# A change to a kernel

A Trainium2 kernel in raw Bass. Each change is traced through the code before it is run; then its result is given, and at the end why.

## The inputs

From the reference program:

~~~python
D_MODEL = 1024
BATCH = 1
SEQ = 128
DEPTH = 2
DEC_BATCH = 1
DEC_SEQ = 256
PAST_LEN = 128
GRID_W = 64
N_ATTN_LAYERS = (DEPTH + 1) // 2
N_FOURIER_LAYERS = DEPTH // 2
HEAD_DIM = 64
ATTN_WIDTH = D_MODEL // 2
N_HEADS = ATTN_WIDTH // HEAD_DIM
N_KV_HEADS = N_HEADS // 4
KV_GROUPS = N_HEADS // N_KV_HEADS
KV_WIDTH = N_KV_HEADS * HEAD_DIM
WINDOW = 128
Q_BLOCK = 128
POOL_WINDOWS = (2, 4, 8, 16)
POOL_GROUPS = len(POOL_WINDOWS)
POOL_WIDTH = D_MODEL // 2
POOL_GROUP_DIM = POOL_WIDTH // POOL_GROUPS
MIX_IN_A = ATTN_WIDTH + 2 * KV_WIDTH + POOL_WIDTH
MIX_OUT_A = ATTN_WIDTH + POOL_WIDTH
FOURIER_GROUPS = 4
FOURIER_WIDTH = D_MODEL
FOURIER_GROUP_DIM = FOURIER_WIDTH // FOURIER_GROUPS
N_EXPERT_GROUPS = 4
EXPERTS_PER_GROUP = 4
N_EXPERTS = N_EXPERT_GROUPS * EXPERTS_PER_GROUP
TOP_K = 2
D_EXPERT = D_MODEL // 2
ROPE_THETA = 10000.0
EPS = 1e-6
NEG = -1e30
kernel_name = "hybrid_dit_window_pool_fourier_hmoe_step"
~~~

The reference program's inputs, by name, type and shape:

~~~text
x_prompt: float32 [1, 128, 1024]
x_sample: float32 [1, 256, 1024]
cache_k: float32 [1, 1, 128, 2, 64]
cache_v: float32 [1, 1, 128, 2, 64]
c: float32 [1, 1024]
c_ctx: float32 [1024]
ada_w: float32 [2, 1024, 6144]
ada_b: float32 [2, 6144]
norm_mix: float32 [2, 1024]
norm_ffn: float32 [2, 1024]
a_w_in: float32 [1, 1024, 1280]
a_q_norm: float32 [1, 64]
a_k_norm: float32 [1, 64]
a_sink: float32 [1, 8]
pool_w: float32 [1, 4, 128, 128]
pool_scale: float32 [1, 512]
a_w_out: float32 [1, 1024, 1024]
f_w_in: float32 [1, 1024, 1024]
f_w_out: float32 [1, 1024, 1024]
router_g_w: float32 [2, 1024, 4]
router_g_b: float32 [2, 4]
router_e_w: float32 [2, 1024, 16]
router_e_b: float32 [2, 16]
moe_w1: float32 [2, 16, 1024, 512]
moe_w3: float32 [2, 16, 1024, 512]
moe_w2: float32 [2, 16, 512, 1024]
~~~

## The kernel

This version passes the check below. Parts that the changes do not touch are left out, as marked.

~~~python
from contextlib import ExitStack
import concourse.bass as bass
from concourse import mybir
import numpy as np
F32 = mybir.dt.float32
F32R = mybir.dt.float32r
BF16 = mybir.dt.bfloat16
I32 = mybir.dt.int32
ALU = mybir.AluOpType
ACT = mybir.ActivationFunctionType
AX = mybir.AxisListType
P = 128
D = 1024
KT = D // P
L = 2
SEQ = 128
DEC = 256
TOK = SEQ + DEC
NT = TOK // P
# ... lines 20 to 30 left out
NE = 16
NG = 4
# ... lines 33 to 36 left out
FD = D // FG
HALF = 512
BLK = 64
PAIRS = 2 * TOK
NPAIR = NE // 2
QUAD = 4 * BLK
HIGH_SPLIT = 768
NQUAD = NE // 4
END_PARTS = [(0, HALF), (HALF, HALF + HALF // 2), (HALF + HALF // 2, D)]
NOV = (PAIRS - NE) // BLK
NTHR = -(-TOK // BLK) - 1
# ... lines 48 to 52 left out
SLOT = KT * HALF
ADA_C = 6 * D // HALF
# ... lines 55 to 61 left out
def constant_columns():
# ... lines 63 to 72 left out
    rows = {
        "iota": np.arange(QUAD),
        "desc": np.tile(np.arange(EPG, 0, -1), NG),
        "limit": BLK * np.arange(1, NTHR + 1),
        "tri": (np.arange(NE)[None, :] < np.arange(NE)[:, None]).astype(float).ravel(),
        "jrow": np.arange(NOV),
        "first": BLK * np.arange(NE),
        "shift": BLK * NE - BLK - BLK * np.arange(NE),
# ... lines 81 to 84 left out
def attention_columns():
# ... lines 86 to 90 left out
    for n, pos in enumerate((tok // GRID_W, tok % GRID_W)):
# ... lines 92 to 158 left out
        before = None
# ... lines 160 to 182 left out
def plan():
# ... lines 184 to 203 left out
    def project(l):
        for hh in range(2):
            for i in range(NT):
                t.add(("out", l, hh, i), "dve")
                if (hh, i) == (1, 1):
# ... lines 209 to 366 left out
def build(nc, x_prompt, x_sample, cache_k, cache_v, ada_w,
# ... lines 368 to 397 left out
    with ctx:
# ... lines 399 to 413 left out
        x = sb("x", [P, NT, D])
        h = sb("h", [P, NT, D])
        T = sb("T", [P, KT, TOK])
        Z = sb("Z", [P, 7424])
        gate_b = sb("gate_b", [P, 2, D])
        special = sb("special", [P, max(N_ATT, N_FOUR)])
        cst = sb("cst", [P, N_CONST])
        before_bf, ones_bf = (sb(f"{k}_bf", [P, P], BF16)[:, :] for k in ("before", "ones"))
        Ms = sb("Ms", [P, NT + 1, NE], BF16)
        ada_row = sb("ada_row", [P, 2, HALF])
# ... lines 424 to 438 left out
        stat = sb("stat", [P, 2, NT])
        first_squares = sb("first_squares", [P, 2, NT])
# ... lines 441 to 453 left out
        zeros = Z[:, at - P - HALF:at]
# ... lines 455 to 488 left out
        aT = zone(FC * 2 * BLK).rearrange("p (k s) -> p k s", k=FC)
# ... lines 490 to 493 left out
        zone(D - HIGH_SPLIT)
        S1 = special[:, 0:NT * QUAD].rearrange("p (t s) -> p t s", t=NT)
        assert at <= 7424
        h_low = sb_over("h_low", [P, NT, D], F32R, "h")
        high_in = NT * QUAD
        assert high_in + 2 * D + HIGH_SPLIT <= N_ATT
        h_high = [sb_over(f"h_high{t}", [P, D], F32R, "special", high_in + t * D) for t in range(2)]
        h_high.append(sb_over("h_high2", [P, HIGH_SPLIT], F32R, "special", high_in + 2 * D))
        h_high.append(sb_over("h_high3", [P, D - HIGH_SPLIT], F32R, "Z", high_at))
# ... lines 503 to 507 left out
        def high_pieces(t, hh):
            cuts = [HALF * hh, HALF * (hh + 1)]
# ... lines 510 to 514 left out
        scratch = special[:, 0:D]
# ... lines 516 to 548 left out
        ys = sb_over("ys", [P, 2, D], F32R, "T")
        Cs = sb_over("Cs", [P, 2, TOK], F32R, "T", 2 * D)
        wg = sb_over("wg", [P, D], F32, "T", D)
        row_weight = sb("row_weight", [P, 2, 2])
        gate_row = sb_over("gate_row", [P, 2, HALF], F32R, "ada_row")
# ... lines 554 to 565 left out
        banks = [ctx.enter_context(nc.psum_tensor(f"bank{i}", [P, HALF], F32)) for i in range(8)]
# ... lines 567 to 614 left out
        steps = ("sel_ready",
# ... lines 616 to 627 left out
                 "gated_out",
                 "down_high",
                 "down_out",
                 "back_full",
                 "back_out")
        pairs = [{k: sem(f"{k}_{l}") for k in steps} for l in range(L)]
        overs = [{k: sem(f"over_{k}_{l}") for k in steps + ("weights", "done")} for l in range(L)]
# ... lines 635 to 639 left out
        def in_halves(n):
# ... lines 641 to 643 left out
            return NS <= 6 * p + m < 3 * 6 or p == NPAIR - 1
        def late_count(n):
            return 16 * sum(in_halves(i) for i in range(n % NS, n + 1, NS))
        def last_use(n, half=1):
            if expert_item(n):
                l, p, m = expert_item(n)
                if m < 4:
                    return pairs[l]["up_full" if half else "up_half"], 2 * p + m // 2 + 1
                return pairs[l]["down_full"], 2 * p + half + 1 + (p == NPAIR - 1 and half)
# ... lines 653 to 655 left out
            for c, m in enumerate(N_WIN):
# ... lines 657 to 676 left out
        def store_tokens(e, i, a, b, backs):
            e.wait_ge(pairs[L - 1]["back_out"], (NPAIR - 1) * 2 * NT + backs)
# ... lines 679 to 681 left out
        def _(sp):
# ... lines 683 to 718 left out
            for n, src in enumerate(before0):
# ... lines 720 to 724 left out
            for l in range(L):
                n0, s, o = n_exp[l], pairs[l], overs[l]
                if l == 1:
                    for n, src in enumerate(before1):
# ... lines 729 to 750 left out
                for j in range(3 * 6, 6 * (NPAIR - 1)):
# ... lines 752 to 754 left out
                with sp.If(blocks > 0):
                    with sp.Fori(0, NOV) as j:
                        with sp.If(j < blocks):
                            sp.wait_ge(s["down_full"], 2 * (NPAIR - 1))
                            sp.wait_ge(o["done"], j + 1)
                            ex = sp.value_load(plan_i[0:1, bass.ds(j, 1)], min_val=0, max_val=NE - 1)
                            for m, w in enumerate((moe_w1, moe_w3, moe_w2)):
                                sp.dma_start(ring[:, m, :], w[l, bass.ds(ex, 1), :, :].rearrange("a p n -> p (a n)"))\
                                  .then_inc(o["weights"], 16)
                sp.wait_ge(o["done"], blocks + 1)
                p = NPAIR - 1
# ... lines 766 to 774 left out
            for i in range(NT):
                store_tokens(sp, i, 0, HALF, i + 1)
            for i in (0, 2):
                store_tokens(sp, i, HALF, D, 2 * NT + i + 1)
# ... lines 779 to 789 left out
        def _(act):
# ... lines 791 to 793 left out
            def rms(s, t):
# ... lines 795 to 798 left out
                act.activation(h[:, t, :], x[:, t, :], ACT.Square, accum_out=stat[:, 0, t:t + 1])
                act.drain()
                act.activation(stat[:, 1, t:t + 1], stat[:, 0, t:t + 1], ACT.Sqrt, scale=1.0 / D, bias=con("eps"))\
                   .then_inc(rms_ready, 1)
            def ada_product(n):
# ... lines 804 to 812 left out
                emptied_inc(act.activation(ada_row[:, n % 2, :], b[:, :], ACT.Copy))
            def ada_read(n):
                l, cc = ADA[n]
                if cc in GATE_CHUNKS:
# ... lines 817 to 819 left out
                    for k in range(2):
                        b = stage_bank(("gate", n, k), act)
                        emptied_inc(act.activation(gate_b[:, k, HALF * (cc % 2):HALF * (cc % 2 + 1)], b[:, :], ACT.Copy))
# ... lines 823 to 837 left out
            def first_affine(j, t):
# ... lines 839 to 846 left out
                if j % 2:
                    stage_bank(key, act)
                    emptied_inc(act.drain())
# ... lines 850 to 859 left out
            def high_part(l, i):
                for hh in range(2):
                    key = ("tokens", l, i, hh)
                    act.wait_ge(full, turn[key][1])
                    for a, e in high_pieces(i, hh):
                        last = act.activation(high(i, a, e), banks[turn[key][0]][:, a - HALF * hh:e - HALF * hh], ACT.Copy)
                    last.then_inc(h_high_out, 1)
            def exps(i, half):
# ... lines 868 to 870 left out
                for n in range(4):
                    pr = heads(i, 4 * half + n, 4 * half + n + 1)[:, 0, 0:w]
                    act.activation(pr, pr, ACT.Exp, bias=nmx[:, n:n + 1], accum_out=den[:, n:n + 1])
                act.activation(es, es, ACT.Exp).then_inc(p_exp, 1)
            def turned(i, half):
                w = SEQ if i == 0 else TOK
                for n in range(4 * half, 4 * half + 4):
                    b = stage_bank(("PT", i, n), act)
                    if NH * i + n >= 4:
                        act.wait_ge(pv_done, (NH * i + n) // 2 - 1)
                    emptied_inc(act.activation(PT[:, n % 4, 0:w], b[:, 0:w], ACT.Copy))
            def z_copy(cc, i):
                if turn[("z", cc, i)][2] == "act":
                    b = stage_bank(("z", cc, i), act)
                    w, a = W_IN_COLS[cc], sum(W_IN_COLS[:cc])
                    emptied_inc(act.activation(z[:, i, a:a + w], b[:, 0:w], ACT.Copy))
            act.wait_ge(small_in, loads[small_in])
            act.activation(rows_silu[:, :], rows[:, :], ACT.Silu).then_inc(cond_rows, 1)
            rms(0, 0)
            ada_product(0)
            rms(0, 1)
            rms(0, 2)
            first_affine(0, 1)
            for j in range(1, 4):
                ada_product(j)
                first_affine(j, 1)
            for cc in range(2):
                for i in range(NT):
                    z_copy(cc, i)
            act.wait_ge(dve_emptied, turn[("z", 1, 2)][3])
            act.wait_ge(act_emptied, turn[("z", 1, 1)][3])
            act.activation(sq[:, :, :], z[:, :, 0:QKW], ACT.Square).then_inc(qk_squares, 1)
            act.wait_ge(qk_sums, 1)
            act.activation(rsq, ssq, ACT.Sqrt, scale=1.0 / HD, bias=con("eps")).then_inc(qk_rms_ready, 1)
            for i in range(NT):
                z_copy(2, i)
            ada_product(4)
            for g in range(NPG + 1):
                if g < NPG:
                    b = stage_bank(("pool", g), act)
                    if g >= 2:
                        act.wait_ge(full, turn[("pooled", g - 2)][1])
                    emptied_inc(act.activation(pooled[:, g % 2, :], b[:, 0:TOK], ACT.Copy))
                if g > 0:
                    b = stage_bank(("pooled", g - 1), act)
                    emptied_inc(act.activation(T[:, 4 + g - 1, :], b[:, 0:TOK], ACT.Identity,
                                               scale=colv[:, R_PS + g - 1:R_PS + g]))
            ada_product(5)
            ada_read(4)
            ada_product(6)
            ada_read(5)
            b = stage_bank("kT", act)
            emptied_inc(act.activation(kT, b[:, 0:TOK + PAST], ACT.Copy))
            for cc in range(NH // 2):
                b = stage_bank(("qT", cc), act)
                emptied_inc(act.activation(qT[:, cc, :], b[:, 0:TOK], ACT.Copy))
            exps(0, 0)
            ada_product(7)
            exps(0, 1)
            ada_product(8)
            ada_product(9)
            turned(0, 0)
            exps(1, 0)
            ada_product(10)
            turned(0, 1)
            exps(1, 1)
            ada(11, 13)
            turned(1, 0)
            exps(2, 0)
            ada_product(13)
            ada(14, 16)
            turned(1, 1)
            exps(2, 1)
            ada_product(16)
            turned(2, 0)
            ada_product(17)
            turned(2, 1)
            def moe(l):
                def silu(s, p):
                    act.wait_ge(s["up_full"], 2 * p + 1)
                    act.activation(sil, psA[:, :], ACT.Silu).then_inc(s["silu_out"], 1)
                def comb_copy(s, p, b, w):
                    act.wait_ge(s["comb_full"], p + 1)
                    for k, (a, e) in enumerate(((0, SEQ), (SEQ, TOK))):
                        act.activation(weighted_rows[0:w, a:e], psK[0][0:w, a:e], ACT.Copy, accum_out=row_weight[0:w, b, k:k + 1])
                    act.activation(Cs[0:w, b, :], psK[0][0:w, 0:TOK], ACT.Sign).then_inc(s["comb_out"], 1)
# ... lines 957 to 966 stand in the diff
                    hidden_cols(s, p)
                s, o = pairs[l], overs[l]
                for step in range(4):
                    act.wait_ge(s["gathered"], step + 1)
                    act.activation(xT[:, 0, 2 * step:2 * step + 2, :], psX[step % 2][:, :].rearrange("p (k s) -> p k s", k=2),
                                   ACT.Copy).then_inc(s["x_cols"], 1)
                for p in range(NPAIR - 1):
                    pair(s, p, p % 2)
                    down_high(s, p, 2 * BLK)
                act.wait_ge(plan_ready, l + 1)
                blocks = act.value_load(plan_i[0:1, NOV:NOV + 1], min_val=0, max_val=NOV)
                with act.If(blocks > 0):
                    with act.Fori(0, NOV) as j:
                        with act.If(j < blocks):
                            act.wait_ge(o["up_full"], 2 * j + 1)
                            act.activation(sil, psA[:, :], ACT.Silu).then_inc(o["silu_out"], 1)
                            comb_copy(o, j, 0, BLK)
# ... lines 984 to 1002 stand in the diff
                    affine(2, 0)
                    affine(2, 1)
                    ada_product(21)
                    affine(2, 2)
                    ada_read(20)
                    ada_read(21)
                    for g in range(FG):
                        b = stage_bank(("uT", 2 * g + 1), act)
                        emptied_inc(act.activation(uT[:, 2 * g + 1, :], b[:, 0:TOK], ACT.Copy))
                    for g in range(FG):
                        for i in range(NT):
                            if turn[("v", i, g)][2] == "act":
                                b = stage_bank(("v", i, g), act)
                                emptied_inc(act.activation(v[:, i, g, :], b[:, 0:VW], ACT.Copy))
                    middle = banks[turn["fM"][0]]
                    def middle_out(g):
                        act.wait_ge(dve_emptied, turn[("fT", 2 * g)][3])
                        for half, row, _ in times(middle[32 * g:32 * g + 1, :], T[0:1, 2 * g + 1, :]):
                            last = act.activation(row, half, ACT.Copy)
                        last.then_inc(middle_out_done, 1)
                    for g in range(FG):
                        b = stage_bank(("fT", 2 * g + 1), act)
                        emptied_inc(act.activation(uT[:, 2 * g + 1, 0:CTX_T + LAT_T], b[:, 0:CTX_T + LAT_T], ACT.Copy))
                        if g > 0:
                            middle_out(g - 1)
                    stage_bank("fM", act)
                    middle_out(FG - 1)
                    emptied_inc(act.drain())
                norm_ffn_act(l)
                high_part(l, 1)
                act.wait_ge(params_in, loads[params_in])
                b = stage_bank(("logits", l), act)
                emptied_inc(act.activation(lrow, b[:, 0:TOK], ACT.Identity, bias=router_b[:, l:l + 1]))
                high_part(l, 2)
                n = LAST_GATE[l]
                act.wait_ge(g_shifted, 2 * l + 2)
                act.activation(eg, dg, ACT.Exp)
                act.activation(ee, de, ACT.Exp).then_inc(g_exp, 1)
                ada_product(n + 1)
                ada_read(n)
                ada_read(n + 1)
                if l == 0:
                    ada_product(20)
                moe(l)
                if l == 0:
                    act.wait_ge(sums_ready, 1)
                    act.dma_start(special[:, 0:N_FOUR], four_const).then_inc(special_in, 16)
            store_tokens(act, 1, HALF, D, 2 * NT + 2)
        @block.vector
        def _(dve):
            def settle():
                dve.drain()
            def emptied_inc(ins):
                ins.then_inc(dve_emptied, 1)
            def bc(ap, *shape):
                return ap.to_broadcast([P, *shape])
            def norm(s, t):
                dve.wait_ge(rms_ready, NT * s + t + 1)
                dve.reciprocal(stat[:, 0, t:t + 1], stat[:, 1, t:t + 1])
                settle()
                dve.tensor_scalar(h[:, t, :], x[:, t, :], stat[:, 0, t:t + 1], None, ALU.mult).then_inc(normed, 1)
            def affine(s, t):
                l, f = s // 2, s % 2
                b = stage_bank(("norm", s, t, 1), dve)
                c = min(t, 1)
                for k in range(4):
                    last = dve.tensor_scalar(T[:, 4 + k, t * P:(t + 1) * P], b[:, k * P:(k + 1) * P],
                                             mcol[:, l, f, 4 + k, 1, c:c + 1], mcol[:, l, f, 4 + k, 0, c:c + 1],
                                             ALU.mult, ALU.add)
                emptied_inc(last)
            def first_affine(j, t):
                key = ("norm", 0, t, j // 2)
                dve.wait_ge(full, turn[key][1])
                c = min(t, 1)
                for k in (2 * j, 2 * j + 1):
                    last = dve.tensor_scalar(T[:, k, t * P:(t + 1) * P], banks[turn[key][0]][:, k % 4 * P:(k % 4 + 1) * P],
                                             mcol[:, 0, 0, k, 1, c:c + 1], mcol[:, 0, 0, k, 0, c:c + 1], ALU.mult, ALU.add)
                last.then_inc(first_cols["dve"], 1)
                if j % 2:
                    stage_bank(key, dve)
                    emptied_inc(dve.drain())
# ... lines 1084 to 1108 left out
            def low_part(l, i):
                for hh in range(2):
                    dve.wait_ge(h_high_out, 2 * NT * l + 2 * i + hh + 1)
                    b = stage_bank(("tokens", l, i, hh), dve)
                    for a, e in high_pieces(i, hh):
                        last = dve.tensor_tensor(h_low[:, i, a:e], b[:, a - HALF * hh:e - HALF * hh], high(i, a, e), ALU.subtract)
                    emptied_inc(last)
            def gated_add(l):
                dve.wait_ge(act_emptied, turn[("gate", MIX_GATE[l] + 1, 1)][3])
                for hh in range(2):
                    for i in range(NT):
                        b = stage_bank(("out", l, hh, i), dve)
                        cs = slice(HALF * hh, HALF * (hh + 1))
                        n = NT * hh + i
                        gated = scratch[:, HALF * (n % 2):HALF * (n % 2 + 1)]
# ... lines 1124 to 1126 left out
                        if hh == 1:
# ... lines 1128 to 1161 left out
            def route(l):
                low_part(l, 1)
                b = stage_bank(("router", l), dve)
                parts = b[:, 0:TOK].rearrange("p (t q n) -> p t n q", t=NT, q=4)[:, :, 0:NG + NE, :]
                emptied_inc(dve.tensor_reduce(lg, parts, AX.X, ALU.add))
# ... lines 1167 to 1208 left out
                dve.tensor_scalar(ge, rank, float(BLK), float(BLK * NE), ALU.is_ge, ALU.mult)
# ... lines 1210 to 1216 left out
                one_hot(pairs[l], QUAD)
# ... lines 1218 to 1236 left out
                dve.scalar_tensor_tensor(off, ovb, float(BLK), con("shift"), ALU.mult, ALU.add)
# ... lines 1238 to 1240 left out
                dve.tensor_scalar(off, off, -float(BLK * NE), 1.0 / (BLK * NE), ALU.add, ALU.mult)
# ... lines 1242 to 1255 left out
                weighted(pairs[l], QUAD)
            def moe(l):
# ... lines 1258 to 1266 left out
                def weights_and_gates(s, p, b, w):
                    dve.wait_ge(s["comb_out"], p + 1)
                    dve.tensor_scalar(wg[0:w, :], gate_b[0:w, 0, :], row_weight[0:w, b, 0:1], None, ALU.mult)
                    settle()
                    dve.scalar_tensor_tensor(wg[0:w, :], gate_b[0:w, 1, :], row_weight[0:w, b, 1:2], wg[0:w, :],
                                             ALU.mult, ALU.add)
                    settle()
                def gated_part(s, p, w, n, a, e):
                    dve.wait_ge(s["down_full"], 2 * p + n + 1)
                    dve.tensor_tensor(wg[0:w, a:e], end_banks[n][0:w, 0:e - a], wg[0:w, a:e], ALU.mult)\
                       .then_inc(s["gated_out"], 1)
                def low_part_of(s, p, w, n, a, e):
                    dve.wait_ge(s["down_high"], 2 * p + n + 1)
                    dve.tensor_tensor(ys[0:w, 1, a:e], wg[0:w, a:e], ys[0:w, 0, a:e], ALU.subtract).then_inc(s["down_out"], 1)
                def down_parts(s, p, w):
                    for hh in range(2):
                        gated_part(s, p, w, hh, HALF * hh, HALF * (hh + 1))
                    settle()
                    for hh in range(2):
                        low_part_of(s, p, w, hh, HALF * hh, HALF * (hh + 1))
                def add_back(s, p, out):
                    for n in range(2 * NT):
                        dve.wait_ge(s["back_full"], p * (2 * NT) + (n + 1))
                        a = x[:, n // 2, HALF * (n % 2):HALF * (n % 2 + 1)]
                        dve.tensor_tensor(a, a, out[n][:, :], ALU.add).then_inc(s["back_out"], 1)
                    settle()
                def last_back(n, i):
                    a, e = END_PARTS[n]
                    j = NT * n + i
                    dve.wait_ge(s["back_full"], (NPAIR - 1) * 2 * NT + j + 1)
                    dve.tensor_tensor(x[:, i, a:e], x[:, i, a:e], psB_end[j][:, 0:e - a], ALU.add)\
                       .then_inc(s["back_out"], 1)
                def end_part(op, n):
                    op(s, NPAIR - 1, 2 * BLK, n, *END_PARTS[n])
                def pair(s, p, b):
                    q, half = p // 2, p % 2
                    if 0 < p < NPAIR - 1:
                        down_parts(s, p - 1, 2 * BLK)
# ... lines 1305 to 1314 left out
                    weights_and_gates(s, p, b, 2 * BLK)
# ... lines 1316 to 1318 left out
                s, o = pairs[l], overs[l]
                dve.sem_inc(o["done"], 1)
                dve.wait_ge(s["gathered"], 4)
                dve.wait_ge(act_emptied, turn[("gate", LAST_GATE[l] + 1, 1)][3])
                for p in range(NPAIR - 1):
                    pair(s, p, p % 2)
                down_parts(s, NPAIR - 2, 2 * BLK)
                dve.wait_ge(plan_ready, l + 1)
                blocks = dve.value_load(plan_i[0:1, NOV:NOV + 1], min_val=0, max_val=NOV)
                with dve.If(blocks > 0):
                    add_back(o, 0, 3 * psK)
                    with dve.Fori(0, NOV) as j:
                        with dve.If(j < blocks):
                            one_hot(o, BLK)
                            settle()
                            weighted(o, BLK)
                            dve.wait_ge(o["gathered"], j + 1)
                            dve.tensor_copy(xT[:, 0, :, 0:BLK], psX[0][:, :].rearrange("p (k s) -> p k s", k=KT))\
# ... lines 1337 to 1340 left out
                            weights_and_gates(o, j, 0, BLK)
                            down_parts(o, j, BLK)
                            add_back(o, j + 1, 3 * psK)
                            dve.drain().then_inc(o["done"], 1)
                    dve.memset(Cs[:, 0, :].bitcast(F32), 0.0)
                dve.drain().then_inc(sums_ready, 1)
                pair(s, NPAIR - 1, 1)
# ... lines 1348 to 1372 left out
            for k, r in enumerate((R_CCTX, R_C)):
# ... lines 1374 to 1395 left out
            dve.tensor_copy(before_bf, con("before"))
# ... lines 1397 to 1522 left out
            for g in range(FG):
                b = stage_bank(("fT", 2 * g), dve)
                dve.wait_ge(act_emptied, turn[("fT", 2 * g + 1)][3])
                for f, ops in enumerate(((ALU.subtract, ALU.add), (ALU.add, ALU.subtract))):
# ... lines 1527 to 1534 left out
        def _(pe):
# ... lines 1536 to 1543 left out
            def item(n, w=HALF):
# ... lines 1545 to 1600 left out
            def project(l, n0):
                for hh in range(2):
                    w = item(n0 + hh)
                    for i in range(NT):
                        b = begin(("out", l, hh, i))
                        if l == 0 and hh == 0:
                            done_by(("oT", i), ("pooled", NPG - 1))
                        for k in range(KT):
                            if l == 1 and (hh, i) == (0, 0):
# ... lines 1610 to 1615 left out
                        if (hh, i) == (1, 1):
# ... lines 1617 to 1621 left out
            def tokens(l, t):
                normed_cols(2 * l + 1, t)
                for hh in range(2):
                    tokens_half(l, t, hh)
            def tokens_half(l, t, hh):
                b = begin(("tokens", l, t, hh))
                for q in range(4):
                    last = pe.transpose(b[:, q * P:(q + 1) * P], T[:, 4 * hh + q, t * P:(t + 1) * P], ident)
# ... lines 1630 to 1674 left out
            def moe(l):
                s, o = pairs[l], overs[l]
# ... lines 1677 to 1721 left out
                def up_part(out, b, s0, ws, k0, k1):
                    for k in range(k0, k1):
                        for u, w in enumerate(ws):
                            last = pe.matmul(out[BLK * u:BLK * (u + 1), :], xT[:, b, k, s0 + BLK * u:s0 + BLK * (u + 1)],
# ... lines 1726 to 1735 left out
                def down_columns(w2, k, a, e):
                    if (a, e) == (HALF, D):
                        return w2[:, FC * a:FC * e].rearrange("p (c k n) -> p c k n", c=2, k=FC)[:, :, k, :]
                    return w2[:, FC * a:FC * e].rearrange("p (k n) -> p k n", k=FC)[:, k, :]
                def down(k, n, ws, a, e):
                    for u, w2 in enumerate(ws):
                        out = end_banks[n][BLK * u:BLK * (u + 1), 0:e - a]
                        if (a, e) == (HALF, D):
                            out = out.rearrange("p (c n) -> p c n", c=2)
                        last = pe.matmul(out, aT[:, k, BLK * u:BLK * (u + 1)],
                                         down_columns(w2, k, a, e), start=(k == 0), stop=(k == FC - 1), skip_group_check=True)
                    return last
                def back_columns(s, t, a, e, b, w, bank):
                    for part in range(2):
                        last = pe.matmul(bank[:, 0:e - a], Cs[0:w, b, t * P:(t + 1) * P], ys[0:w, part, a:e],
                                         start=(part == 0), stop=(part == 1))
                    last.then_inc(s["back_full"], 1)
                def back(s, n, b, w, bank):
                    hh = n % 2
                    back_columns(s, n // 2, HALF * hh, HALF * (hh + 1), b, w, bank)
                def pair(p):
                    q, half, b = p // 2, p % 2, p % 2
                    first, last, late = p == 0, p == NPAIR - 1, p >= NPAIR - 2
# ... lines 1759 to 1800 left out
                    def backs(n0, n1):
                        for n in range(n0, n1):
# ... lines 1803 to 1811 left out
                            if n == 5:
                                pe.wait_ge(s["back_out"], added + 1)
                            back(s, n, 1 - b, 2 * BLK, psB[n])
# ... lines 1815 to 1818 left out
                    s0 = 2 * BLK * half
# ... lines 1820 to 1825 left out
                    if p >= 2:
                        pe.wait_ge(s["back_out"], added)
                    combine_rows(s, s0, 2 * BLK)
# ... lines 1829 to 1843 left out
                    else:
                        backs(2, 2 * NT)
                        pe.wait_ge(s["gated_out"], 2 * p)
                    pe.wait_ge(s["act_cols"], p + 1)
                    ws = slots(4)
                    def last_backs(n):
                        pe.wait_ge(s["down_out"], 2 * p + n + 1)
                        for t in range(NT):
                            j = NT * n + t
                            if j > 6:
                                pe.wait_ge(s["back_out"], (NPAIR - 1) * 2 * NT + j - 6)
                            back_columns(s, t, *END_PARTS[n], 1, 2 * BLK, psB_end[j])
                    arrive(4, 0)
                    for k in range(FC):
                        done = down(k, 0, ws, 0, HALF)
                    done.then_inc(s["down_full"], 1)
                    arrive(4, 1)
                    if not last:
                        for k in range(FC):
                            done = down(k, 1, ws, HALF, D)
                        done.then_inc(s["down_full"], 1)
                        return
                    pe.wait_ge(s["comb_out"], NPAIR)
                    for k in range(FC):
                        done = down(k, 1, ws, *END_PARTS[1])
                    done.then_inc(s["down_full"], 1)
                    pe.wait_ge(s["back_out"], (NPAIR - 1) * 2 * NT)
                    for k in range(FC):
# ... lines 1872 to 1875 left out
                        done = down(k, 2, ws, *END_PARTS[2])
                    done.then_inc(s["down_full"], 1)
# ... lines 1878 to 1882 left out
                for p in range(NPAIR - 1):
# ... lines 1884 to 1886 left out
                with pe.If(blocks > 0):
                    pe.wait_ge(s["comb_out"], NPAIR - 1)
                    pe.wait_ge(s["down_out"], 2 * (NPAIR - 1))
                    pe.wait_ge(s["back_out"], (NPAIR - 2) * 2 * NT)
                    pe.wait_ge(s["act_cols"], NPAIR - 1)
                    for n in range(2 * NT):
                        if n >= 2:
                            pe.wait_ge(o["back_out"], n - 1)
                        back(o, n, 0, 2 * BLK, psK[n % 2])
                    with pe.Fori(0, NOV) as j:
                        with pe.If(j < blocks):
                            pe.wait_ge(o["sel_ready"], j * NT + NT)
                            gather(psX[0], 0, KT, BLK).then_inc(o["gathered"], 1)
# ... lines 1900 to 1907 left out
                            combine_rows(o, 0, BLK)
                            pe.wait_ge(o["act_cols"], j + 1)
                            for hh in range(2):
                                for k in range(FC):
                                    done = down(k, hh, [ring[:, 2, :]], HALF * hh, HALF * (hh + 1))
                                done.then_inc(o["down_full"], 1)
                            pe.wait_ge(o["comb_out"], j + 1)
                            pe.wait_ge(o["down_out"], 2 * j + 2)
                            for n in range(2 * NT):
                                pe.wait_ge(o["back_out"], j * (2 * NT) + (2 * NT + n - 1))
                                back(o, n, 0, BLK, psK[n % 2])
                pair(NPAIR - 1)
            pe.wait_ge(zeros_ready, 1)
            for _ in range(2):
                pe.matmul(banks[7][:, :], zeros[:, 0:P], zeros[:, P:P + HALF], start=True, stop=True)
# ... lines 1923 to 1928 left out
            for _ in range(4):
                pe.matmul(banks[7][:, 0:HALF // 2], zeros[:, 0:P], zeros[:, P:P + HALF // 2], start=True, stop=True)
# ... lines 1931 to 1952 left out
            def keep_warm(n, w=HALF):
# ... lines 1954 to 1956 left out
            keep_warm(1, HALF // 2)
# ... lines 1958 to 2033 left out
            def values(i, half, between=None):
# ... lines 2035 to 2042 left out
                def products(n):
                    done_by(("PT", i, n + 1))
                    for k, kt in enumerate(keys):
# ... lines 2046 to 2059 left out
                if half:
                    pe.drain().then_inc(full, 1)
# ... lines 2062 to 2144 left out
def kernel(**inputs):
# ... lines 2146 to 2151 left out
    heads = arrays["a_w_out"][:, 0:AW].reshape(1, NKV, NH // NKV, HD, D).transpose(0, 2, 1, 3, 4)
    arrays["a_w_out"] = np.concatenate([heads.reshape(1, AW, D), arrays["a_w_out"][:, AW:]], 1)
# ... lines 2154 to 2163 left out
    w = arrays["ada_w"].reshape(L, D, 2, 3, KT, P)
    turned = np.stack([w[:, :, :, 0], w[:, :, :, 1]], -2).reshape(L, D, 2, 2 * D)
    arrays["ada_w"] = np.concatenate([turned, w[:, :, :, 2].reshape(L, D, 2, D)], -1).reshape(L, D, 6 * D)
    arrays["ada_w"] = np.stack(by_partition(arrays["ada_w"], [HALF] * ADA_C), 1)
    arrays["a_w_in"] = np.concatenate(by_partition(arrays["a_w_in"][0], W_IN_COLS), 1)
    for name in ("a_w_out", "f_w_in", "f_w_out"):
        arrays[name] = np.stack(by_partition(arrays[name][0], [HALF, HALF]))
    for name, widths in (("moe_w1", [DE]), ("moe_w3", [DE]), ("moe_w2", [e - a for a, e in END_PARTS])):
# ... lines 2172 to 2179 left out
    outs = {"y_prompt": (1, SEQ, D), "y_sample": (1, DEC, D),
# ... lines 2181 to 2186 left out
~~~

## The check

Each version is built for the chip and then run in the instruction-level simulator with its race detector on. The run must end, and the outputs must be finite and agree with the reference within bounds. A version can fail by a data race, a semaphore race, a deadlock, NaN or inf, wrong values, a read of memory that it has not written, or a refusal by the build. The simulator fills memory that was never written with NaN and refuses most reads of bytes that still belong to an earlier tile. The race detector takes semaphore waits and drains, with what follows from them, as order. Queue order serves between TensorE's matmuls and transposes, except in the row-tile case below; on another engine it does not order a compute instruction's write after an earlier compute instruction's read, whatever the distance. It also counts as data races, when nothing orders them, two engines on one PSUM bank and 32-partition quadrant, reads included; two matmuls from different row tiles of one tiling mode into one bank and quadrant; and two Pool instructions in which different Q7 cores both read or both write the same 16 partitions, the cores being counted from each operand's start partition. A wait on an engine's compute instruction covers its earlier compute instructions. Most reads of SBUF or PSUM bytes last written under another tensor's name are refused, padding included.

## Change 1, to the kernel above

~~~diff
--- before.py
+++ after.py
@@ -957,10 +957,15 @@
                 def hidden_cols(s, p):
                     act.wait_ge(s["mid_full"], p + 1)
                     act.activation(aT, psA[:, :].rearrange("p (k s) -> p k s", k=FC), ACT.Copy).then_inc(s["act_cols"], 1)
-                def down_high(s, p, w, parts=((0, HALF), (HALF, D))):
-                    for n, (a, e) in enumerate(parts):
-                        act.wait_ge(s["gated_out"], 2 * p + n + 1)
-                        act.activation(ys[0:w, 0, a:e], wg[0:w, a:e], ACT.Copy).then_inc(s["down_high"], 1)
+                def high_part_of(s, p, w, n, a, e):
+                    act.wait_ge(s["gated_out"], 2 * p + n + 1)
+                    act.activation(ys[0:w, 0, a:e], wg[0:w, a:e], ACT.Copy).then_inc(s["down_high"], 1)
+                def down_high(s, p, w):
+                    for hh in range(2):
+                        high_part_of(s, p, w, hh, HALF * hh, HALF * (hh + 1))
+                def squares_of_first_half(i):
+                    act.wait_ge(s["back_out"], (NPAIR - 1) * 2 * NT + i + 1)
+                    act.activation(h[:, i, 0:HALF], x[:, i, 0:HALF], ACT.Square, accum_out=first_squares[:, 0, i:i + 1])
                 def pair(s, p, b):
                     silu(s, p)
                     comb_copy(s, p, b, 2 * BLK)
@@ -984,19 +989,21 @@
                             hidden_cols(o, j)
                             down_high(o, j, BLK)
                 pair(s, NPAIR - 1, 1)
-                down_high(s, NPAIR - 1, 2 * BLK, END_PARTS)
+                for n, (a, e) in enumerate(END_PARTS):
+                    if l == 0 and n == len(END_PARTS) - 1:
+                        squares_of_first_half(0)
+                        squares_of_first_half(1)
+                    high_part_of(s, NPAIR - 1, 2 * BLK, n, a, e)
+                if l == 0:
+                    squares_of_first_half(2)
             for l in range(L):
                 if l == 1:
                     act.activation(stat[:, 1, 0:1], con("eps"), ACT.Sqrt)
-                    done = END_PARTS[-1][0]
-                    for i in range(NT):
-                        act.wait_ge(pairs[0]["back_out"], (NPAIR - 1) * 2 * NT + NT + i + 1)
-                        act.activation(h[:, i, 0:done], x[:, i, 0:done], ACT.Square, accum_out=first_squares[:, 0, i:i + 1])
                     act.drain()
                     act.activation(first_squares[:, 1, :], first_squares[:, 0, :], ACT.Identity, scale=1.0 / D, bias=con("eps"))
                     for i in range(NT):
                         act.wait_ge(x_ready, NT + i + 1)
-                        act.activation(h[:, i, done:], x[:, i, done:], ACT.Square, accum_out=stat[:, 0, i:i + 1])
+                        act.activation(h[:, i, HALF:], x[:, i, HALF:], ACT.Square, accum_out=stat[:, 0, i:i + 1])
                         act.drain()
                         act.activation(stat[:, 1, i:i + 1], stat[:, 0, i:i + 1], ACT.Sqrt, scale=1.0 / D,
                                        bias=first_squares[:, 1, i:i + 1]).then_inc(rms_ready, 1)
~~~

### Trace

1. The diff, in order.
 - `down_high` loses its `parts` argument. Its body moves into `high_part_of(s, p, w, n, a, e)`, which waits on `gated_out`, reads `wg`, writes `ys[.,0,.]` and increments `down_high`.
 - A new `squares_of_first_half(i)` waits on `s["back_out"]`, reads `x[:, i, 0:512]`, and writes `h[:, i, 0:512]` and `first_squares[:, 0, i]`.
 - The tail of `moe(l)` becomes a loop over the three `END_PARTS`. For l == 0, squares 0 and 1 come before part 2 and square 2 after it.
 - In the l == 1 prologue the old loop of squares over `0:768` goes, with its waits on `back_out` ≥ 42+3+i+1. The later square starts at `HALF` instead of 768.

2. Constants. NE = 16, so NPAIR = 8; NT = 3. `END_PARTS` is (0,512), (512,768), (768,1024). `(NPAIR - 1) * 2 * NT` = 42. The old `done` was 768, and the columns now split as 0:512 plus 512:1024. Together they cover all 1024 once, so the sum of squares is complete.

3. `high_part_of` for p = 7: waits on `gated_out` ≥ 15, 16, 17 for n = 0, 1, 2, the same numbers as the old body with `END_PARTS`. Pairs 0 to 6 run `down_high(s, p, 2 * BLK)` with halves at 2p+1 and 2p+2. The overflow call `down_high(o, j, BLK)` passes three arguments, which fit the new signature. The left-out lines might call it with four, but the calls visible to act are these. This part is equivalent.

4. `squares_of_first_half(i)` waits on `back_out` ≥ 43, 44, 45. On DVE, `last_back(n, i)` has j = 3n + i, and for n = 0 it adds psB_end[j] into `x[:, i, 0:512]` and increments `back_out`. If `back_out` stands at 42 before those, 43+i is the completion of x[:, i, 0:512]. Earlier increments: `add_back(s, p, ...)` gives six per pair, seven pairs by 42. `store_tokens(sp, i, 0, HALF, i + 1)` uses the same count in layer 1, which confirms that 43+i means columns 0:512 of token tile i. Later writes of x in layer 0 go only to columns 512:768 (n = 1) and 768:1024 (n = 2). Hence no write of 0:512 follows until layer 1's gated add.

5. Could the new waits form a cycle? Squares 0 and 1 stand before ACT's part 2, so ACT does not perform `down_high` 17 until `back_out` ≥ 44. Who produces `back_out` 43 and 44? DVE `last_back(0, 0)` and `(0, 1)`, which need `back_full` 43 and 44 from PE `last_backs(0)`, which needs `down_out` ≥ 2·7+0+1 = 15. `down_out` 15 needs DVE `low_part_of` n = 0, which needs `down_high` 15, which ACT gives before the squares. What remains is the DVE order after `pair(s, NPAIR - 1, 1)`, at left-out lines 1348 to 1372: DVE must not do `low_part_of` n = 2 (waiting `down_high` ≥ 17) before `last_back(0, 0)` and `(0, 1)`. Equally PE must issue `last_backs(0)` before anything needing `down_out` 17.

6. On PE, printed lines after part 1: `pe.wait_ge(s["back_out"], (NPAIR - 1) * 2 * NT)`, then k-loop `down(k, 2, ws, *END_PARTS[2])` with left-out lines 1872 to 1875 inside it, then `down_full` and left-out 1878 to 1882, where the `last_backs` calls lie. Lines 1872 to 1875 sit inside the k loop, before down for part 2, and may place `last_backs(0)` at some k. Either way `last_backs(0)` waits only on `down_out` 15 and does not depend on ACT's part 2. `last_backs(2)` needs `down_out` 17 and would come naturally after 0.

7. On DVE the interleave is unseen: `end_part(gated_part, n)`, `end_part(low_part_of, n)` and `last_back(n, i)` occur in left-out lines 1348 to 1372. A natural pipeline is gated 0, gated 1, low 0, low 1, gated 2, some `last_back(0, i)`, low 2, the rest. The change's split, 0 and 1 before part 2 and 2 after, suggests that DVE does `last_back(0, 0)` and `(0, 1)` before low 2. If DVE does low 2 first, the kernel deadlocks. One printed fact bears on it: psB_end has at least seven tiles of reuse distance (`if j > 6` wait `back_out` ≥ 42 + j − 6), so j = 7 waits for 43 and j = 8 for 44, both in `last_backs(2)`. This orders PE's last two products after `last_back(0, 0)` and `(0, 1)` but says nothing of low 2. The DVE order stays unprinted and is not guessed.

8. Is the read of x ordered against other users? In layer 0, gated_add and norms finished long before. Writes to x[:, i, 0:512] end at 43+i, and the ACT wait covers it. DVE's next write to x[:, i, 0:512] is layer 1's gated add, far behind norm `rms_ready`, which ACT gives after these squares. Closed.

9. Is `h[:, i, 0:512]` free when the square writes it? h is overlaid by `h_low` ("h", F32R), the gather operand. Its readers are the PE gathers of layer 0. With the old placement the write came after `back_out` ≥ 46; now after 43. All `gather`s for pair 7 must precede. `back_out` 43 follows `back_full` 43, a PE increment; `back_full` 43 needs `down_out` 15, after `down_full` 15, itself after the up matmuls of pair 7, which take xT from the gather. A wait on an engine's compute instruction covers its earlier compute instructions, so all gathers, overflow ones included, are covered. `h_low` was written by DVE earlier and so also ordered.

10. The name rule: most reads of bytes last written under another tensor's name are refused. The square writes h under the name h; the old code did too. No gather reads `h_low` after. In layer 1 DVE `norm` style writes h before PE reads. Closed by step 9.

11. `first_squares[:, 0, i]`: three accumulations, then `act.drain()` before the Identity that reads column 0. The l == 1 prologue keeps `act.activation(stat[:, 1, 0:1], con("eps"), ACT.Sqrt)` then the drain, so the read is ordered. Layer 0's use of `first_squares` elsewhere is not printed; the tensor has its own storage.

12. WAW between ACT's own writes: the squares write h[:, i, 0:512], the later squares h[:, i, 512:1024]; disjoint now. Nothing overlaps on `stat`: columns [1, 0] are written by the Sqrt warm-up before the drain, then rewritten after drains.

13. Between squares 2 and the l == 1 prologue, ACT does `act.wait_ge(sums_ready, 1)` and `act.dma_start(special[:, 0:N_FOUR], four_const)`. This overwrites `special`, holding `h_high`, `S1` and `scratch`. `sums_ready` was incremented by `dve.drain()` before pair 7, and PE's reads of h_high were ordered through ACT's later waits; ACT's last `gated_out` 17 wait remains before the DMA, and now `back_out` 45 as well. Stronger, not weaker.

14. Waits that went with the removed loop: `back_out` ≥ 46, 47, 48 covered x[:, i, 512:768]. Those columns are now read by the later square, after `act.wait_ge(x_ready, NT + i + 1)`. The old code read 768:1024 there, so x_ready covers `last_back(2, i)`, a DVE instruction. `last_back(1, i)` has j = 3+i, and `back_full` 46+i comes before 49+i, so on DVE it is issued earlier unless reversed; the wait on x_ready covers it if that increment is on a later compute instruction of DVE, or comes behind a DVE drain that follows it. Closed, if x_ready comes in one of these ways after all of tile i.

15. Numerics: stat = Sqrt(sum(512:1024)/D + (sum(0:512)/D + eps)), the same mean. `h` is scratch output. The ACT function change to Square between Copies has no effect on the values.

16. Weighing. Data, ordering and sums close. The riskiest place is the new ACT wait on `back_out` 44 before part 2, closed on PE by `down_out` 15; the DVE order is not printed, and the only open fault is a deadlock there. No printed line shows it. The forecast is a pass.

Verdict before the run: it passes the check (chance of passing: 77 in 100).

### Result

The version passed the check. It also gave the right result on a Trainium2 chip.

## Why change 1 passed

A near version failed with a data race:

~~~text
RaceCondition: Single-core race (core 0)
READ(first_squares_77) without proper synchronization with prior op WRITE(first_squares_77) which is Activation instruction #208, but this READ is only synchronized with Activation instructions through #207.
Prior Instruction I-1045 : ACT Activation wait:S[back_out_0]>=43 out=[dt.float32@h_51_set:[[3072, 128], [1, 512]], dt.float32@first_squares_77_set:[[6, 128], [1, 1]]] in=[dt.float32@x_50_set:[[3072, 128], [1, 512]], 0, 1, 0] func=ActivationFunctionType.Square 
[cut]
~~~

From that version to this one:

~~~diff
--- before.py
+++ after.py
@@ -1000,4 +1000,5 @@
                 if l == 1:
                     act.activation(stat[:, 1, 0:1], con("eps"), ACT.Sqrt)
+                    act.drain()
                     act.activation(first_squares[:, 1, :], first_squares[:, 0, :], ACT.Identity, scale=1.0 / D, bias=con("eps"))
                     for i in range(NT):
~~~

The moved squares write `first_squares[:, 0, i:i + 1]` through `accum_out` on ACT, and the Identity in the l == 1 prologue reads all three columns on the same engine. What keeps this right is the `act.drain()` that the change leaves between them, now after `act.activation(stat[:, 1, 0:1], con("eps"), ACT.Sqrt)`.

The near version differs only by lacking that drain. Its message names I-1045, the Square with `wait:S[back_out_0]>=43`, so `squares_of_first_half(0)`, Activation #208. A read of `first_squares` was synchronized only through #207. The message cuts off the reader; the Identity is the only printed read of those bytes.

The deciding rule is the check's: waits and drains give order, and queue order does not serve on ACT. The Vector page shows a like hazard on the chip: without a semaphore, a ScalarE accumulator output used as the next op's `scale` was read stale on trn2. Here it is the Identity's input, with the Sqrt of `stat` in between, a case which that page does not give; no chip run of the near version is shown.

The new wait on `back_out` before part 2 would deadlock if DVE did part 2's `low_part_of` before `last_back(0, 1)`. That DVE order is left out; the passing run shows no deadlock.

The trace in hindsight. The forecast was right. Step 11 decided it: "`act.drain()` before the Identity that reads column 0" is exactly the line whose absence races in the near version.

Step 10 is false in "No gather reads `h_low` after": `moe(l)` runs for l = 1 as well, and its gathers read the bytes again, after `low_part` has rewritten them as `h_low`.

Step 7 left the DVE order open, since those lines are left out, and step 16 carried that open doubt; the passing run settles that no such deadlock occurs. Step 14 was conditional on where `x_ready` is incremented, which is not printed; the passing run shows no race there.

To carry over. When ScalarE squares with `accum_out` are moved earlier, check that a drain, or a semaphore wait that covers the last of them, still stands between the last of them and the same engine's read of the accumulated columns.
